# A change to a kernel

A Trainium2 kernel in raw Bass. Each change is traced through the code before it is run; then its result is given, and at the end why.

## The inputs

From the reference program:

~~~python
D_MODEL = 1024
BATCH = 1
SEQ = 256
DEPTH = 2
FOX_HEADS = 8
FOX_HEAD_DIM = 64
FOX_WIDTH = FOX_HEADS * FOX_HEAD_DIM
MLA_HEADS = 8
MLA_NOPE_DIM = 64
MLA_ROPE_DIM = 32
MLA_V_DIM = 64
MLA_WIDTH = MLA_HEADS * MLA_V_DIM
D_MIX = FOX_WIDTH + MLA_WIDTH
Q_LORA_RANK = 256
KV_LORA_RANK = 128
ROPE_THETA = 10000.0
IN_WIDTH = 3 * FOX_WIDTH + FOX_HEADS + Q_LORA_RANK + KV_LORA_RANK + MLA_ROPE_DIM
Q_BLOCK = 128
N_GROUPS = 8
EXPERTS_PER_GROUP = 4
N_EXPERTS = N_GROUPS * EXPERTS_PER_GROUP
TOP_K_IN_GROUP = 2
D_EXPERT = 256
EXPERT_BLOCK = 128
NORM_EPS = 1e-6
MIX_WIDTH = D_MODEL // 2
RET_HEAD_DIM = 128
RET_HEADS = MIX_WIDTH // RET_HEAD_DIM
RET_CHUNK = 128
ROPE_BASE = 10000.0
RWKV_HEAD_DIM = 64
RWKV_HEADS = MIX_WIDTH // RWKV_HEAD_DIM
DECAY_LORA = 64
AAA_LORA = 64
GATE_LORA = 128
CONV_WIDTH = 3
N_BRANCHES = 3
RET_COLS = 4 * MIX_WIDTH
RWKV_COLS = 3 * MIX_WIDTH + DECAY_LORA + AAA_LORA + GATE_LORA
CONV_COLS = 3 * MIX_WIDTH
N_GROUPS_2 = 4
TOP_K = 2
def setup_inputs(seed=0):
    out = dict(first_inputs(seed))
    for name, value in second_inputs(seed + 1).items():
        if name != "x":
            out[name + "_2"] = value
    return out
def setup_inputs(seed=0):
    import zlib
    import numpy as np
    out = dict(_drawn_inputs(seed))
    spreads = {}
    factors = {'q_norm': 2.889,
     'norm1_g_2': 3.206,
     'norm2_g_2': 3.994,
     'final_norm_g_2': 8.601,
     'b_ada_2': 2.672,
     'b_gate_2': 8.0,
     'ret_gn_g_2': 8.0,
     'rwkv_k_k_2': 17.804,
     'rwkv_gn_g_2': 29.979,
     'b_router_group_2': 22.755,
     'b_router_expert_2': 7.081}
    for name, (base, spread) in spreads.items():
        noise = np.random.default_rng([zlib.crc32(name.encode()), seed]).standard_normal(out[name].shape)
        drawn = base * np.exp(spread * noise) if base else spread * noise
        out[name] = __import__('jax').numpy.asarray(drawn.astype(out[name].dtype))
    for name, factor in factors.items():
        out[name] = (out[name] * factor).astype(out[name].dtype)
    return out
~~~

## The kernel

This version passes the check below. Parts that the changes do not touch are left out, as marked.

~~~python
from contextlib import ExitStack
import numpy as np
import concourse.bass as bass
from concourse import mybir
F32 = mybir.dt.float32
I32 = mybir.dt.int32
ALU = mybir.AluOpType
ACT = mybir.ActivationFunctionType
AX = mybir.AxisListType.X
P = 128
L = 2
T = 256
TT = T // P
D = 1024
KT = D // P
# ... lines 16 to 31 left out
RING = 6
SLOT = 4096
# ... lines 34 to 52 left out
        freq = np.float32(10000.0) ** (-np.arange(half, dtype=np.float32) / np.float32(half))
        put(f"freq{half}", np.tile(freq.astype(np.float32)[None, :], (P, 1)))
    lg = np.log1p(-np.exp2(-5.0 - np.arange(RH, dtype=np.float32))).astype(np.float32)
    rel = (p[None, :] - p[:, None]).astype(np.float32)
    scale = np.float32(P ** -0.5)
    put("ret_in", np.stack([np.where(rel >= 0, np.exp(lg[h] * np.maximum(rel, 0)), 0) * scale for h in range(RH)], 1))
    put("ret_k", np.exp(lg[None, :] * (P - 1 - p[:, None])) * scale)
    put("ret_q", np.exp(lg[None, :] * (p[:, None] + 1.0)))
    same = p[:, None] // CH == p[None, :] // CH
    put("before", same & (p[:, None] < p[None, :]))
    put("upto", same & (p[:, None] <= p[None, :]))
    put("after", same & (p[:, None] > p[None, :]))
    put("chunk", p[:, None] // CH == np.arange(NCH)[None, :])
    put("iota", np.tile(np.arange(1.0, 33.0)[None, :], (P, 1)))
    put("start", np.tile((np.arange(T) % CH == 0)[None, :], (P, 1)))
    put("inner", np.tile((np.arange(T) % CH != 0)[None, :], (P, 1)))
    return np.ascontiguousarray(np.concatenate(cols, 1))
CONST_TABLE = constants()
VEC1, VEC2, VECG = {}, {}, {}
VEC1_PARTS = [("attn_norm", 8), ("q_norm", 2), ("kv_norm", 1), ("fox_out_norm", 4), ("mla_out_norm", 4), ("ffn_norm", 8)]
VEC2_PARTS = [("norm1_g_2", 8), ("norm2_g_2", 8), ("b_ada_2", 48), ("ret_gn_g_2", 4), ("rwkv_mu_2", 14), ("rwkv_w0_2", 4),
              ("rwkv_a0_2", 4), ("rwkv_k_k_2", 4), ("rwkv_k_a_2", 4), ("rwkv_r_k_2", 4), ("rwkv_gn_g_2", 4),
              ("conv_w_2", 12), ("b_gate_2", 24)]
VECG_PARTS = [("final_norm", 8), ("final_norm_g_2", 8)]
for _table, _parts in ((VEC1, VEC1_PARTS), (VEC2, VEC2_PARTS), (VECG, VECG_PARTS)):
    _at = 0
    for _name, _n in _parts:
        _table[_name] = (_at, _at + _n)
        _at += _n
N1 = sum(n for _, n in VEC1_PARTS)
N2 = sum(n for _, n in VEC2_PARTS)
NV = sum(n for _, n in VECG_PARTS)
R1_N, R2_N = NG1 + NE, NG2 + NE
# ... lines 86 to 92 stand in the diff
    with ctx:
        def sb(name, shape, dt=F32):
            return ctx.enter_context(nc.sbuf_tensor(name, shape, dt))
        owners, layer_sems = [ctx], []
        def sem(name):
            s = owners[-1].enter_context(nc.semaphore(name))
            layer_sems.append(s)
            return s
        def step(eng, s):
            count = [0]
            def run(ins):
                count[0] += 1
                ins.then_inc(s, 1)
                eng.wait_ge(s, count[0])
            return run
        ring = sb("ring", [P, RING, SLOT])
        hT = sb("hT", [P, KT, T])
        xnT = sb("xnT", [P, KT, T])
        cst = sb("cst", [P, CONST_TABLE.shape[1]])
        vec = sb("vec", [P, max(N1, N2)])
        vecg = sb("vecg", [P, NV])
        row = sb("row", [1, 64])
        small = sb("small", [P, SMALL1])
        rope_tab = sb("rope_tab", [P, 2, TT, ROPE // 2])
        ret_tab = sb("ret_tab", [P, 2, TT, P // 2])
        arena = sb("arena", [P, 17920])
        mod = sb("mod", [P, 6 * KT])
        mod_sums = sb("mod_sums", [P, L, 6 * KT])
        gains = sb("gains", [P, 2, KT])
        offs = sb("offs", [P, 112], I32)
        meta = sb("meta", [P, 2], I32)
        spare = sb("spare", [P, 2])
        pc = sb("pc", [P, MT, TT * NCH])
# ... lines 126 to 138 left out
        def ar(at, *shape, n=P):
            size = int(np.prod(shape))
            v = arena[0:n, at:at + size]
            if len(shape) == 2:
                v = v.rearrange("p (a b) -> p a b", a=shape[0])
            if len(shape) == 3:
                v = v.rearrange("p (a b c) -> p a b c", a=shape[0], b=shape[1])
            return v
        sets = [dict(loaded=[sem(f"w_loaded{i}_{s}") for s in range(RING)], used=sem(f"w_used{i}"), vec_in=sem(f"vec_in{i}")) for i in range(2)]
        turn = [0]
        def w_loaded(s):
            return sets[turn[0]]["loaded"][s]
        def w_used():
            return sets[turn[0]]["used"]
        def load(sp, n, src, width=SLOT):
            if n >= RING:
                sp.wait_ge(w_used(), n - RING + 1)
            sp.dma_start(ring[:, n % RING, 0:width], src).then_inc(w_loaded(n % RING), 16)
        def load_early(sp, n, src, width=SLOT):
            sp.dma_start(ring[:, n, 0:width], src).then_inc(sets[1 - turn[0]]["loaded"][n], 16)
        def arrived(pe, n):
            pe.wait_ge(w_loaded(n % RING), 16 * (n // RING + 1))
        def chunk(n, kt, width):
            return ring[:, n % RING, 0:kt * width].rearrange("p (k w) -> p k w", k=kt)
        def vectors_early(sp, model, l, i):
            vec_in = sets[i]["vec_in"]
            if model == 1:
                parts = ((vec[:, 0:N1], "vec1"), (row[:, 0:HEADS], "row1"), (small[:], "small1"))
            else:
                parts = ((vec[:, 0:N2], "vec2"), (row[:, 0:R2_N], "row2"), (small[:, 0:SMALL2], "small2"))
            for dest, name in parts:
                sp.dma_start(dest, dram[name][l]).then_inc(vec_in, 16)
        def first_chunks(model, l):
            if model == 1:
                return [(dram["w_in1"][l, n], SLOT) for n in range(3)] + [(dram["w_rest1"][l], KT * REST)] + [(dram["w_o1"][l, n], SLOT) for n in range(2)]
            return [(dram["w_conv2"][l, n], SLOT) for n in range(3)] + [(dram["w_in2"][l, n + 4], SLOT) for n in range(3)]
# ... lines 175 to 193 stand in the diff
            s_dve = sem("setup_dve")
            angles = sem("angles_ready")
            pos_i = arena[:, 0:2 * TT].bitcast(I32)
            pos_f = ar(8, 2 * TT)
            turns = ar(16, 2, TT, 80)
            turns_i = arena[:, 400:400 + 320].bitcast(I32)
            ang = ar(800, 2, TT, 80)
            ang2 = ar(1200, 2, TT, 80)
            neg = ar(1600, 2, TT, 80)
            half = (ROPE // 2, P // 2)
            with nc.Block() as block:
                @block.sync
                def _(sp):
                    sp.dma_start(cst[:], dram["consts"]).then_inc(in_loaded, 16)
                    sp.dma_start(hT[:], dram["x"]).then_inc(x_loaded, 16)
                    sp.dma_start(vecg[:], dram["vecg"]).then_inc(in_loaded, 16)
                    sp.dma_start(pos_i[:, 0:TT], dram["positions"]).then_inc(in_loaded, 16)
                    sp.dma_start(pos_i[:, TT:2 * TT], dram["positions_2"]).then_inc(in_loaded, 16)
                    sp.dma_start(c_all, dram["c_row"]).then_inc(c_loaded, 16)
                    vectors_early(sp, 1, 0, 0)
                    for n, (src, width) in enumerate(first_chunks(1, 0)[0:4]):
                        load(sp, n, src, width)
                @block.vector
                def _(dve):
                    then = step(dve, s_dve)
                    dve.wait_ge(in_loaded, 64)
                    then(nc.vector.tensor_copy(pos_f, pos_i))
                    for a in (ang, ang2):
                        then(nc.vector.memset(a, 0.0))
                    for w in range(2):
                        for t in range(TT):
                            then(nc.vector.tensor_scalar(ang[:, w, t, 0:half[w]], K(f"freq{half[w]}"),
# ... lines 226 to 249 left out
                def _(act):
                    act.wait_ge(c_loaded, 16)
                    nc.scalar.activation(c_all, c_all, ACT.Silu)
# ... lines 253 to 259 left out
        def norm_sems(tag):
            return tuple(sem(f"{tag}_{n}") for n in ("added", "sq", "sum", "root"))
        def norm_squares(act, sems, b, known=False):
            added, sq_ready, sum_ready, root_ready = sems
# ... lines 264 to 269 left out
            nc.scalar.activation(rstd, b[:, 0:T], ACT.Sqrt, scale=1.0 / D, bias=EPS).then_inc(root_ready, 1)
        def norm_sums(pe, sems, b, ks=range(KT)):
            added, sq_ready, sum_ready, root_ready = sems
# ... lines 273 to 276 left out
                    last.then_inc(sum_ready, 1)
        def norm_rstd(dve, sems):
            added, sq_ready, sum_ready, root_ready = sems
            dve.wait_ge(root_ready, 1)
            nc.vector.reciprocal(rstd, rstd)
        def norm_scale(dve, scaled, gain, dest):
            for k in range(KT):
                last = nc.vector.scalar_tensor_tensor(dest[:, k, :], hT[:, k, :], gain[:, k:k + 1], rstd, ALU.mult, ALU.mult)
                if scaled is not None:
                    last.then_inc(scaled, 1)
        def norm_shift(act, scaled, shifted, shift):
            for k in range(KT):
                act.wait_ge(scaled, k + 1)
                nc.scalar.activation(xnT[:, k, :], xnT[:, k, :], ACT.Identity, bias=shift[:, k:k + 1]).then_inc(shifted, 1)
        fqT, fkT = ar(0, 4, T), ar(1024, 4, T)
        fv = ar(2048, TT, MW)
        rest = ar(3072, TT, REST)
        latn = ar(3920, TT, QR + KVR)
        cqT, ckvT = ar(4688, 2, T), ar(5200, T)
        qS = ar(5456, TT, HEADS * QKD).rearrange("p t (h d) -> p t h d", d=QKD)
        kS = ar(6992, TT, HEADS * QKD).rearrange("p t (h d) -> p t h d", d=QKD)
        vS = ar(8528, TT, MW)
        qmT, kmT = ar(9552, HEADS, T, n=QKD), ar(11600, HEADS, T, n=QKD)
        mixT = ar(13648, KT, T)
        lf = ar(15696, TT, HEADS)
        uq = small[:, 0:2 * UQ_N].rearrange("p (k n) -> p k n", k=2)
        ukv = small[:, 2 * UQ_N:2 * UQ_N + UKV_N]
        wr1 = small[:, 2 * UQ_N + UKV_N:SMALL1].rearrange("p (k n) -> p k n", k=KT)
        def moe1_chunk(l, n):
            return dram["w_exp1"][l, n - MOE1]
        def project1(l, ada):
            scaled = sem("n1a_scaled")
            places = (4096, 8192)
# ... lines 310 to 317 stand in the diff
                    for n in range(MOE1, MOE1 + 4):
                        load(sp, n, moe1_chunk(l, n))
                @block.tensor
                def _(pe):
                    for n in range(2):
                        arrived(pe, n)
                        w = chunk(n, KT, MW)
                        for j in range(4):
                            for k in range(KT):
                                if n == 0 and j == 0:
                                    pe.wait_ge(scaled, k + 1)
                                last = nc.tensor.matmul(bank[2 * n + j // 2][:, T * (j % 2):T * (j % 2) + T], w[:, k, P * j:P * j + P],
                                                        xnT[:, k, :], start=k == 0, stop=k == KT - 1)
                        last.then_inc(w_used(), 1)
                    for n, width in ((2, MW), (3, REST)):
                        arrived(pe, n)
                        w = chunk(n, KT, width)
                        for t in range(TT):
                            o = bank[2 * n + t]
                            for k in range(KT):
                                last = nc.tensor.matmul(o[:, 0:width], xnT[:, k, P * t:P * t + P], w[:, k, :],
                                                        start=k == 0, stop=k == KT - 1)
                                if k == 0 and n == 3:
                                    nc.tensor.matmul(o[:, 0:HEADS], K("ones", 1), row[0:1, 0:HEADS], start=False, stop=False)
                        last.then_inc(w_used(), 1)
                dests = [fqT[:, 0:2], fqT[:, 2:4], fkT[:, 0:2], fkT[:, 2:4], fv[:, 0], fv[:, 1], rest[:, 0], rest[:, 1]]
                @block.scalar
                def _(act):
                    for b in (0, 2, 4, 6):
                        act.wait_ge(w_used(), b // 2 + 1)
                        nc.scalar.copy(dests[b], bank[b][:, 0:REST if b == 6 else 512])
                @block.vector
                def _(dve):
                    dve.wait_ge(sets[turn[0]]["vec_in"], 48)
# ... lines 352 to 359 stand in the diff
            for o, a, b in ((tmp[0], x1, cos), (tmp[1], x2, sin), (tmp[2], x2, cos)):
                nc.vector.tensor_tensor(o, a, b, ALU.mult)
            then(nc.vector.tensor_tensor(tmp[3], x1, sin, ALU.mult))
            nc.vector.tensor_tensor(x1, tmp[0], tmp[1], ALU.subtract)
            then(nc.vector.tensor_tensor(x2, tmp[2], tmp[3], ALU.add))
        def latents():
            sq_ready, ms_ready, root_ready, lat_ready, turned, lat_T, q_ready, kv_ready, kv_ready2, q_in_sbuf, forget_e, forget_l = (
                sem(f"lat_{n}") for n in ("sq", "ms", "root", "lat", "turned", "T", "q", "kv", "kv2", "qsb", "fe", "fl"))
            s_dve = sem("lat_dve")
            junk = ar(9552, QR)
            ss = ar(15712, 4)
            e = ar(15720, TT, HEADS)
            kr = rest[:, :, REST - ROPE:REST]
            kr1, kr2 = kr[:, :, 0:ROPE // 2], kr[:, :, ROPE // 2:ROPE]
            tmp = [ar(9900 + 256 * i, TT, HEADS * ROPE // 2).rearrange("p t (h d) -> p t h d", h=HEADS) for i in range(4)]
            tmpk = [ar(9900 + 32 * i, TT, ROPE // 2) for i in range(4)]
            fl = rest[:, :, 0:HEADS]
            with nc.Block() as block:
                @block.scalar
                def _(act):
                    for i in range(4):
                        t, lo, n = i % 2, (HEADS, HEADS + QR)[i // 2], (QR, KVR)[i // 2]
                        nc.scalar.activation(junk[:, 0:n], rest[:, t, lo:lo + n], ACT.Square, accum_out=ss[:, i:i + 1]).then_inc(sq_ready, 1)
                        act.wait_ge(sq_ready, i + 1)
                    act.wait_ge(ms_ready, 1)
                    nc.scalar.activation(ss, ss, ACT.Sqrt).then_inc(root_ready, 1)
                    act.wait_ge(forget_e, 1)
                    nc.scalar.activation(e, e, ACT.Exp, scale=-1.0).then_inc(forget_l, 1)
                    act.wait_ge(forget_l, 1)
                    nc.scalar.activation(e, e, ACT.Ln, bias=1.0).then_inc(forget_l, 1)
                    for t in range(TT):
                        act.wait_ge(q_ready, t + 1)
                        for g in range(2):
# ... lines 393 to 443 left out
        def turn_qk():
            turned = sem("qk_turned")
# ... lines 446 to 464 left out
        def attention():
            NH = 2 * HEADS
            COLS = P + T
            z_free, decay_ready, scores_ready, z_ready, top_ready, e_ready, r_ready, p_ready, p_turned, pT_ready, out_ready, out_taken = (
                sem(f"att_{n}") for n in ("zfree", "decay", "scores", "z", "top", "e", "r", "p", "turned", "pT", "out", "taken"))
            s_dve = sem("att_dve")
# ... lines 471 to 485 left out
            with nc.Block() as block:
# ... lines 487 to 555 left out
                        if i < NH:
                            softmax(i)
                        if 1 <= i <= NH:
                            finish(i - 1)
                        if i + 2 < HEADS:
                            decays(i + 2)
                        if i >= 4 and i % 2 == 0:
                            take((i - 4) // 2)
                @block.scalar
                def _(act):
                    def exps(h):
                        act.wait_ge(top_ready, h + 1)
                        for t, (a, b) in enumerate(parts):
                            nc.scalar.activation(zb[h % 3][:, a:b], zb[h % 3][:, a:b], ACT.Exp, bias=top[h % 2][:, t:t + 1],
                                                 accum_out=tot[h % 2][:, t:t + 1]).then_inc(e_ready, 1)
                    def to_sbuf(h):
                        act.wait_ge(p_turned, h + 1)
                        if h >= 2:
                            act.wait_ge(out_ready, h - 1)
                        nc.scalar.copy(pT[h % 2], bank[2 + h % 2][:, 0:COLS]).then_inc(pT_ready, 1)
                    for i in range(NH + 1):
                        if i < NH:
                            exps(i)
                        if i >= 1:
                            to_sbuf(i - 1)
        def head_rms_out(l, ada):
            sq_ready, sums_ready, log_ready, rstd_ready, mix_ready, proj_ready = (
                sem(f"mix_{n}") for n in ("sq", "sums", "log", "rstd", "ready", "proj"))
            norms = norm_sems("n1b")
            heads = ar(4096, KT, T)
            places = (0, 6144)
            out_bank = lambda j: bank[(4, 5, 6, 7, 1, 2, 3, 4)[j]]
            gain = vec[:, VEC1["fox_out_norm"][0]:VEC1["mla_out_norm"][1]]
# ... lines 589 to 596 stand in the diff
                def _(act):
                    nc.scalar.preload_act_table_set("natural_log_exp_and_others")
                    for b in range(4):
                        act.wait_ge(sums_ready, b + 1)
                        nc.scalar.activation(heads[:, 2 * b:2 * b + 2, :], bank[b][:, :].rearrange("p (a t) -> p a t", a=2), ACT.Ln, scale=1.0 / HD, bias=EPS).then_inc(log_ready, 1)
                        act.wait_ge(log_ready, b + 1)
                        nc.scalar.activation(heads[:, 2 * b:2 * b + 2, :], heads[:, 2 * b:2 * b + 2, :], ACT.Exp, scale=-0.5).then_inc(rstd_ready, 1)
                    norm_squares(act, norms, bank[0])
                @block.tensor
                def _(pe):
                    for b in range(4):
                        pe.wait_ge(sq_ready, b + 1)
                        nc.tensor.matmul(bank[b][:, :], K("blk64"), heads[:, 2 * b:2 * b + 2, :], start=True, stop=True).then_inc(sums_ready, 1)
                    for n in range(4, 6):
                        arrived(pe, n)
                        w = chunk(n, KT, MW)
                        for j in range(4):
                            if n == 5 and j == 3:
                                pe.wait_ge(norms[0], 1)
                            for k in range(KT):
                                if n == 4 and j == 0:
                                    pe.wait_ge(mix_ready, k + 1)
                                last = nc.tensor.matmul(out_bank(4 * (n - 4) + j)[:, 0:T], w[:, k, P * j:P * j + P], mixT[:, k, :],
                                                        start=k == 0, stop=k == KT - 1)
                            last.then_inc(w_used() if j == 3 else proj_ready, 1)
                            if n == 5 and j >= 2:
                                norm_sums(pe, norms, bank[0], range(4 * (j - 2), 4 * (j - 2) + 4))
                @block.vector
                def _(dve):
                    for b in range(4):
                        nc.vector.tensor_tensor(heads[:, 2 * b:2 * b + 2, :], mixT[:, 2 * b:2 * b + 2, :], mixT[:, 2 * b:2 * b + 2, :], ALU.mult).then_inc(sq_ready, 1)
                    for j in range(KT):
                        dve.wait_ge(rstd_ready, j // 2 + 1)
                        nc.vector.scalar_tensor_tensor(mixT[:, j, :], mixT[:, j, :], gain[:, j:j + 1], heads[:, j, :], ALU.mult,
                                                       ALU.mult).then_inc(mix_ready, 1)
# ... lines 632 to 639 stand in the diff
                                dve.wait_ge(w_used(), n + 1)
                            nc.vector.tensor_tensor(hT[:, j, :], hT[:, j, :], out_bank(j)[:, 0:T], ALU.add).then_inc(norms[0], 1)
                    norm_rstd(dve, norms)
        qt, kt_, vt = (ar(1024 * i, TT, MW) for i in range(3))
        sgT = ar(3072, MT, T)
        mixed = ar(4096, 14, T)
        rT, kT, vT = (ar(4096 + 1024 * i, MT, T) for i in range(3))
        lowT = ar(7168, 2, T)
        convT = [ar(7680 + 1024 * i, MT, T) for i in range(3)]
        y_ret, y_rwkv, y_conv = (ar(10752 + 1024 * i, MT, T) for i in range(3))
        lora_wa, lora_g = small[:, 0:MW], small[:, MW:2 * MW]
        wr2 = small[:, 2 * MW:2 * MW + KT * R2_N].rearrange("p (k n) -> p k n", k=KT)
        def load2(sp, l, n):
            if n < RWKV:
                load(sp, n, dram["w_conv2"][l, n - CONV])
            elif n < LORA:
                load(sp, n, dram["w_in2"][l, n - RWKV + 4])
            elif n == LORA:
                load(sp, n, dram["w_low2"][l], KT * 2 * P)
            elif n < MERGE:
                load(sp, n, dram["w_in2"][l, n - RET])
            elif n < OUT2:
                load(sp, n, dram["w_merge2"][l, n - MERGE])
            elif n < MOE2:
                load(sp, n, dram["w_o2"][l, n - OUT2])
            else:
                load(sp, n, dram["w_exp2"][l, n - MOE2])
        qd, kd = ar(15872, RH, P), ar(16384, RH, P)
        def halves(x):
            v = x.rearrange("p t (h d) -> p t h d", h=RH)
            return v[:, :, :, 0:64], v[:, :, :, 64:P]
        def project2(l):
            s_dve = sem("p2_dve")
            before = ar(13824, 14, T)
            mu, cw = V2("rwkv_mu_2"), V2("conv_w_2")
            taken = [sem("p2_act_taken"), sem("p2_dve_taken")]
            scaled, shifted = sem("n2a_scaled"), sem("n2a_shifted")
# ... lines 677 to 687 left out
            with nc.Block() as block:
                @block.sync
                def _(sp):
                    for n in range(RING, MERGE + RING):
# ... lines 692 to 724 left out
                def _(dve):
# ... lines 726 to 757 left out
                    then(nc.vector.tensor_tensor(mod[:], mod_sums[:, l, :], V2("b_ada_2"), ALU.add))
# ... lines 759 to 772 left out
        def retention(l):
            turned, qk_ready, s_ready, st_ready, o_ready, o_taken = (sem(f"ret_{n}") for n in ("turned", "qk", "s", "st", "o", "taken"))
# ... lines 775 to 818 left out
        def head_norm(tag, y, sq, sums, n, eps, gain, finish):
            mean_ready, flat, sq_ready, var_ready, log_ready, rstd_ready = (sem(f"{tag}_{x}") for x in ("mean", "flat", "sq", "var", "log", "rstd"))
            s_dve = sem(f"{tag}_dve")
# ... lines 822 to 860 left out
        def rwkv_inputs():
            low_ready, lora_ready, s_ready, a_ready, kk_ready, sq_ready, ss_ready, ms_ready, log_ready, kn_ready, cum_ready, ex_in, rk_ready, rk_sum = (
                sem(f"wkv_{n}") for n in ("low", "lora", "s", "a", "kk", "sq", "ss", "ms", "log", "kn", "cum", "exin", "rk", "rksum"))
            s_dve = sem("wkv_dve")
# ... lines 865 to 870 left out
            with nc.Block() as block:
                @block.scalar
                def _(act):
                    nc.scalar.preload_act_table(ACT.Sigmoid)
                    nc.scalar.activation(lowT[0:64, 0, :], lowT[0:64, 0, :], ACT.Tanh).then_inc(low_ready, 1)
                    nc.scalar.activation(lowT[:, 1, :], lowT[:, 1, :], ACT.Sigmoid).then_inc(low_ready, 1)
                    act.wait_ge(kk_ready, 1)
                    nc.scalar.activation(sq, khT, ACT.Square).then_inc(sq_ready, 1)
                    for j in range(MT):
                        act.wait_ge(lora_ready, 1)
                        nc.scalar.activation(wT[:, j, :], bank[j // 2][:, T * (j % 2):T * (j % 2) + T], ACT.Sigmoid, bias=V2("rwkv_w0_2")[:, j:j + 1]).then_inc(s_ready, 1)
                    for j in range(MT):
                        act.wait_ge(lora_ready, 2)
                        nc.scalar.activation(aT[:, j, :], bank[2 + j // 2][:, T * (j % 2):T * (j % 2) + T], ACT.Sigmoid, bias=V2("rwkv_a0_2")[:, j:j + 1]).then_inc(a_ready, 1)
# ... lines 885 to 949 left out
        def rwkv_turn():
            turned = sem("wkvt_turned")
# ... lines 952 to 974 left out
        def rwkv_solve():
            mats, masked, akv_ready, x_ready, sq_done, pow_ready, x_prod, fin_ready, fin_taken, y_set = (
                sem(f"sol_{n}") for n in ("mats", "masked", "akv", "x", "sqr", "pow", "xprod", "fin", "taken", "yset"))
            s_dve = sem("sol_dve")
# ... lines 979 to 1079 left out
        def rwkv_chain():
            gh_ready, gh_taken, next_ready, state_ready, y_ready, y_taken = (
                sem(f"chn_{n}") for n in ("gh", "taken", "next", "state", "y", "ytaken"))
            s_dve = sem("chn_dve")
# ... lines 1084 to 1120 left out
                    pe.wait_ge(y_taken, NCH)
                    products(1, 1)
                    chain(1)
                @block.vector
                def _(dve):
                    then = step(dve, s_dve)
                    nc.vector.memset(S[0], 0.0).then_inc(state_ready, 1)
                    blocks = K("blk64").unsqueeze(1).broadcast_to([P, 2, P])
                    for t in range(TT):
                        if t:
                            dve.wait_ge(state_ready, NCH * t + 1)
                        for f in range(2):
                            dve.wait_ge(gh_ready, 2 * t + f + 1)
                            for c in range(NCH):
                                o = bank[4 * f + c][:, :].rearrange("p (q k s) -> p q k s", q=2, k=2)
                                nc.vector.tensor_tensor(G[f][:, :, c, :], o[:, :, 0, :], blocks, ALU.mult)
                                last = nc.vector.tensor_tensor(H[f][:, :, c, :], o[:, :, 1, :], blocks, ALU.mult)
                            then(last)
                            nc.vector.tensor_tensor(H[f], H[f], pc[:, 2 * f:2 * f + 2, NCH * t:NCH * t + NCH].unsqueeze(3).broadcast_to([P, 2, NCH, P]), ALU.mult)
                            flat = G[f].rearrange("p q c s -> p (q c) s")
                            nc.vector.tensor_tensor(flat, flat, K("ident").unsqueeze(1).broadcast_to([P, 2 * NCH, P]), ALU.add).then_inc(gh_taken, 1)
                        dve.wait_ge(gh_taken, 2 * t + 2)
                        for c in range(NCH):
                            n = NCH * t + c
                            dve.wait_ge(next_ready, n + 1)
                            for q in range(4):
                                last = nc.vector.scalar_tensor_tensor(S[(n + 1) % 2][:, q, :], s_bank[:, P * q:P * q + P], pc[:, q, n:n + 1], H[q // 2][:, q % 2, c, :], ALU.mult, ALU.add)
                            last.then_inc(state_ready, 1)
                            dve.wait_ge(y_ready, n + 1)
                            ys = y_rwkv[:, :, P * t + CH * c:P * t + CH * c + CH]
                            nc.vector.tensor_tensor(ys, ys, y_bank[:, 0:4 * CH].rearrange("p (q s) -> p q s", q=4), ALU.add).then_inc(y_taken, 1)
        merged = ar(14848, KT, T)
# ... lines 1153 to 1165 stand in the diff
                        n = MERGE + 3 * i
                        for d in range(KT):
                            m = KT * i + d
                            if d % 4 == 0:
                                arrived(pe, n + d // 4)
                            if m >= 8:
                                pe.wait_ge(taken, m - 7)
                            w = chunk(n + d // 4, KT, MW)
                            for k in range(KT):
                                last = nc.tensor.matmul(bank[m % 8][:, 0:T], w[:, k, P * (d % 4):P * (d % 4) + P], xnT[:, k, :], start=k == 0, stop=k == KT - 1)
                            if d % 4 == 3:
                                last.then_inc(w_used(), 1)
                            if d == 0:
                                arrived(pe, n + 2)
                            w = chunk(n + 2, MT, D)
                            for k in range(MT):
                                last = nc.tensor.matmul(bank[m % 8][:, T:2 * T], w[:, k, P * d:P * d + P], ys[i][:, k, :], start=k == 0, stop=k == MT - 1)
# ... lines 1183 to 1188 stand in the diff
                            if d < KT - 1:
                                act.wait_ge(pair_ready, (KT - 1) * i + d + 1)
                            else:
                                act.wait_ge(w_used(), MERGE + 3 * i + 3)
                            if m >= 4:
                                act.wait_ge(taken, m - 3)
                            nc.scalar.activation(sg[:, m % 4, :], bank[m % 8][:, 0:T], ACT.Sigmoid, bias=V2("b_gate_2")[:, m:m + 1]).then_inc(gate_ready, 1)
# ... lines 1196 to 1203 stand in the diff
                        else:
                            nc.vector.tensor_tensor(tmp[:, m % 2, :], sg[:, m % 4, :], bank[m % 8][:, T:2 * T], ALU.mult).then_inc(taken, 1)
                            dve.wait_ge(taken, m + 1)
                            then(nc.vector.tensor_tensor(merged[:, d, :], merged[:, d, :], tmp[:, m % 2, :], ALU.add))
        def project_out2(l):
            proj_ready = sem("o2_proj")
            out_bank = lambda d: bank[(0, 1, 2, 3, 5, 6, 7, 0)[d]]
            norms = norm_sems("n2b")
            with nc.Block() as block:
                @block.sync
                def _(sp):
                    for n in range(MOE2 + 4, MOE2 + RING):
                        load2(sp, l, n)
                @block.tensor
                def _(pe):
                    for n in range(OUT2, OUT2 + 2):
                        arrived(pe, n)
                        w = chunk(n, KT, MW)
                        for j in range(4):
                            if n > OUT2 and j == 3:
                                pe.wait_ge(norms[0], 1)
                            for k in range(KT):
                                last = nc.tensor.matmul(out_bank(4 * (n - OUT2) + j)[:, 0:T], w[:, k, P * j:P * j + P], merged[:, k, :],
                                                        start=k == 0, stop=k == KT - 1)
                            last.then_inc(w_used() if j == 3 else proj_ready, 1)
                        norm_sums(pe, norms, bank[4], range(2) if n == OUT2 else range(2, KT))
                @block.scalar
                def _(act):
                    norm_squares(act, norms, bank[4])
                @block.vector
                def _(dve):
                    for d in range(KT):
                        if d % 4 < 3:
                            dve.wait_ge(proj_ready, d // 4 * 3 + d % 4 + 1)
                        else:
                            dve.wait_ge(w_used(), OUT2 + d // 4 + 1)
# ... lines 1240 to 1253 left out
        xtok = ar(0, TT, D)
# ... lines 1255 to 1257 left out
        Yw = ar(4608, D)
# ... lines 1259 to 1263 left out
        def moe(tag, feed, n0, f, wr, ng, bias_row, gain, shift, gate_col, after):
# ... lines 1265 to 1270 left out
            logits_ready, gs_ready, ge_ready, zs_ready, ze_ready, tok_turned, tok_taken, sel_ready, rank_ready, tables_ready = (
                sem(f"{tag}_{n}") for n in ("logits", "gs", "ge", "zs", "ze", "turned", "ttaken", "sel", "rank", "tables"))
            s_dve = sem(f"{tag}_dve")
            scaled, lgT_ready, lg_turned = (sem(f"{tag}_{n}") for n in ("scaled", "lgT", "lgturned"))
            shifted = sem(f"{tag}_shifted") if shift is not None else scaled
            norms = norm_sems("nx")
            onehot_ready, low_gathered, high_gathered, low_taken, high_taken, silu_ready, hid_made, hid_turned, hidT_ready, gw_ready, gw_turned, gwT_ready, y1_done, y1_taken, y0_taken, sum_ready = (
                sem(f"{tag}_{n}") for n in ("onehot", "xlow", "xhigh", "xlowtaken", "xhightaken", "silu", "hid", "hidturned", "hidT", "gw", "gwturned", "gwT", "y1", "y1taken", "y0taken", "sum"))
# ... lines 1279 to 1295 left out
            def slot(n):
                return (n0 + n) % RING
# ... lines 1298 to 1303 left out
            with nc.Block() as block:
                @block.sync
                def _(sp):
                    def fetch(q, n):
                        sp.dma_start(ring[:, slot(n), :], feed(q, n)).then_inc(w_loaded(slot(n)), 16)
                    for n in range(RING, per_turn):
                        sp.wait_ge(w_used(), n0 + n - RING + 1)
# ... lines 1311 to 1314 left out
                    if per_turn == RING:
                        for q in range(1, NQ):
                            last_item = sp.value_load(offs[0:1, LAST_AT + q - 1:LAST_AT + q], min_val=0, max_val=ITEMS * per_turn)
                            for n in range(RING):
# ... lines 1319 to 1321 left out
                    else:
                        n_items = items(sp)
                        with sp.Fori(1, n_items) as it:
                            q = sp.value_load(offs[0:1, bass.ds(QUAD_AT + it, 1)], min_val=0, max_val=NQ - 1)
                            for n in range(per_turn):
                                sp.wait_ge(w_used(), it * per_turn + (n0 + n - RING + 1))
                                fetch(q, n)
                        past_end = n_items * per_turn
                    if after:
                        ahead = first_chunks(*after)
                        for n in range(RING):
                            sp.wait_ge(w_used(), past_end + (n0 + n - RING + 1))
                            load_early(sp, slot(n), *ahead[slot(n)])
                @block.tensor
                def _(pe):
# ... lines 1337 to 1383 left out
                    def item(it, more, first_item=False):
                        if first_item:
                            loads = 0
                        elif per_turn == RING:
                            loads = pe.value_load(offs[0:1, bass.ds(LOADS_AT + it, 1)], min_val=0, max_val=16 * NQ)
                        else:
                            loads = it * (16 * per_turn // RING)
                        def here(n):
                            pe.wait_ge(w_loaded(slot(n)), loads + 16 * ((n0 + n) // RING + 1))
# ... lines 1393 to 1423 left out
                        for j in range(ft):
                            n = n_gu + j
                            here(n)
                            for half, o in ((1, y1_bank), (0, y0_bank)):
                                for e in range(QUAD):
                                    at = D * e + MW * half
# ... lines 1430 to 1444 left out
                def _(act):
# ... lines 1446 to 1469 left out
                    def item(it, more):
# ... lines 1471 to 1478 left out
                        nc.scalar.copy(Yw[:, MW:D], y1_bank[:, :]).then_inc(y1_taken, 1)
# ... lines 1480 to 1618 left out
        def store():
            scaled, stored = sem("nf2_scaled"), sem("out_stored")
# ... lines 1621 to 1631 left out
        for l in range(L):
            with ExitStack() as stack:
                owners.append(stack)
                layer_sems.clear()
                ada = ada_sems()
                project1(l, ada)
# ... lines 1638 to 1640 left out
                head_rms_out(l, ada)
                moe("e1", lambda q, n: dram["w_exp1"][l, 6 * q + n], MOE1, F1, wr1, NG1, None, V1("ffn_norm"), None, None, (1, 1) if l + 1 < L else (2, 0))
# ... lines 1643 to 1645 left out
        for l in range(L):
            with ExitStack() as stack:
# ... lines 1648 to 1659 left out
                moe("e2", lambda q, n: dram["w_exp2"][l, q * 12 + n], MOE2, F2, wr2, NG2, row[0:1, 0:R2_N], gains[:, 1, :], mod[:, 24:32], mod[:, 40:48], (2, l + 1) if l + 1 < L else None)
# ... lines 1661 to 1674 left out
def by_rows(w):
    l, ne, k, n = w.shape
    kk = SLOT // (4 * n)
    w = w.reshape(l, ne // 4, 4, k // (kk * P), kk, P, n)
    return np.moveaxis(w, (2, 3, 4, 5), (5, 2, 4, 3)).reshape(l, ne // 4, k // (kk * P), P, SLOT)
def packed(parts, inputs, layered=True):
    return np.concatenate([columns(inputs[n].reshape(L, -1) if layered else inputs[n].reshape(-1)) for n, _ in parts], -1)
def layouts(i):
# ... lines 1683 to 1689 left out
    a["row1"] = i["b_f"].reshape(L, 1, HEADS)
# ... lines 1691 to 1694 left out
    a["w_exp1"] = np.concatenate([by_rows(np.concatenate([i["w_gate"], i["w_up"]], -1)), by_rows(i["w_down"])], 2).reshape(L, -1, P, SLOT)
    w2 = i["w_in_2"]
    a["vec2"] = packed(VEC2_PARTS, i)
    a["row2"] = np.concatenate([i["b_router_group_2"], i["b_router_expert_2"]], -1).reshape(L, 1, R2_N)
    ada = i["w_ada_2"].reshape(L, D, -1, 4, P)
    a["w_ada2"] = np.moveaxis(ada, 1, -1).swapaxes(2, 3).reshape(L, -1, P, SLOT)
    a["c_row"] = np.broadcast_to(i["c_2"].reshape(1, D), (P, D))
# ... lines 1702 to 1704 left out
    gates = in_chunks(i["w_gate_2"]).reshape(L, 3, 2, P, SLOT)
    a["w_merge2"] = np.concatenate([gates, tiled(i["w_branch_2"])[:, :, None]], 2).reshape(L, 9, P, SLOT)
# ... lines 1707 to 1709 left out
    a["w_exp2"] = np.concatenate([by_rows(i[f"w_exp_{n}_2"]) for n in ("gate", "up", "down")], 2).reshape(L, -1, P, SLOT)
    return {k: np.ascontiguousarray(v) for k, v in a.items()}
def kernel(**inputs):
# ... lines 1713 to 1716 left out
    dram = {n: nc.dram_tensor(f"in_{n}", a.shape, mybir.dt.from_np(a.dtype), kind="ExternalInput").ap() for n, a in arrays.items()}
    out = nc.dram_tensor("out", (P, KT, T), F32, kind="ExternalOutput").ap()
    build(nc, dram, out)
    r = run_bass_kernel_spmd(nc, [{f"in_{n}": a for n, a in arrays.items()}], core_ids=[0])
    y = np.asarray(r.results[0]["out"])
    return np.ascontiguousarray(np.moveaxis(y, 0, 1).reshape(D, T).T).reshape(1, T, D)
~~~

## The check

Each version is built for the chip and then run in the instruction-level simulator with its race detector on. The run must end, and the outputs must be finite and agree with the reference within bounds. A version can fail by a data race, a semaphore race, a deadlock, NaN or inf, wrong values, a read of memory that it has not written, or a refusal by the build. The simulator fills memory that was never written with NaN and refuses most reads of bytes that still belong to an earlier tile.

## Change 1, to the kernel above

~~~diff
--- before.py
+++ after.py
@@ -86,7 +86,7 @@
 SMALL1 = 2 * UQ_N + UKV_N + KT * R1_N
 SMALL2 = 2 * MW + KT * R2_N
 CONV, RWKV, LORA, RET, MERGE, OUT2, MOE2 = 0, 3, 6, 7, 11, 20, 22
-ADA1, ADA2 = 8, 4
+ADA_CHUNKS, ADA_P1, ADA_HEADS = 12, 4, 2
 MOE1 = 6
 def build(nc, dram, out):
     ctx = ExitStack()
@@ -175,19 +175,21 @@
         c_all = ar(15744, D)
         def ada_sems():
             return [sem(f"ada_in{i}") for i in range(2)], sem("ada_used")
-        def ada_load(sp, sems, l, i, places):
+        def ada_load(sp, sems, l, ch, i, places):
             ada_in, ada_used = sems
             if i >= 2:
                 sp.wait_ge(ada_used, i - 1)
-            sp.dma_start(ar(places[i % 2], SLOT), dram["w_ada2"][l, i]).then_inc(ada_in[i % 2], 16)
-        def ada_dots(dve, sems, l, i, places):
+            sp.dma_start(ar(places[i % 2], SLOT), dram["w_ada2"][l, ch]).then_inc(ada_in[i % 2], 16)
+        def ada_dots(dve, sems, l, ch, i, places, c, js=range(4)):
             ada_in, ada_used = sems
-            dve.wait_ge(ada_in[i % 2], 16 * (i // 2 + 1))
-            for j in range(4):
+            if js[0] == 0:
+                dve.wait_ge(ada_in[i % 2], 16 * (i // 2 + 1))
+            for j in js:
                 w = ar(places[i % 2] + D * j, D)
-                last = nc.vector.scalar_tensor_tensor(w, w, 1.0, c_all, ALU.mult, ALU.mult,
-                                                      accum_out=mod_sums[:, l, 4 * i + j:4 * i + j + 1])
-            last.then_inc(ada_used, 1)
+                last = nc.vector.scalar_tensor_tensor(w, w, 1.0, c, ALU.mult, ALU.mult,
+                                                      accum_out=mod_sums[:, l, 4 * ch + j:4 * ch + j + 1])
+            if j == 3:
+                last.then_inc(ada_used, 1)
         def setup():
             in_loaded, x_loaded, c_loaded = sem("in_loaded"), sem("x_loaded"), sem("c_loaded")
             sums = norm_sems("n1a0")
@@ -310,8 +312,8 @@
             with nc.Block() as block:
                 @block.sync
                 def _(sp):
-                    for i in range(ADA1):
-                        ada_load(sp, ada, l, i, places)
+                    for i in range(ADA_P1):
+                        ada_load(sp, ada, 0, ADA_P1 * l + i, i, places)
                     if l == 0:
                         for n in range(4, 6):
                             load(sp, n, *first_chunks(1, 0)[n])
@@ -352,8 +354,8 @@
                     norm_scale(dve, scaled, V1("attn_norm"), xnT)
                     for b in (1, 3, 5, 7):
                         if b < 7:
-                            for i in ((0, 1, 2), (3, 4, 5), (6, 7))[b // 2]:
-                                ada_dots(dve, ada, l, i, places)
+                            for i in ((0, 1), (2,), (3,))[b // 2]:
+                                ada_dots(dve, ada, 0, ADA_P1 * l + i, i, places, c_all)
                         dve.wait_ge(w_used(), b // 2 + 1)
                         nc.vector.tensor_copy(dests[b], bank[b][:, 0:REST if b == 7 else 512])
         def rotate(then, x1, x2, cos, sin, tmp):
@@ -589,8 +591,8 @@
             with nc.Block() as block:
                 @block.sync
                 def _(sp):
-                    for i in range(ADA1, ADA1 + ADA2):
-                        ada_load(sp, ada, l, i, places)
+                    for i in range(ADA_HEADS):
+                        ada_load(sp, ada, 0, L * ADA_P1 + ADA_HEADS * l + i, ADA_P1 + i, places)
                     for n in range(MOE1 + 4, MOE1 + 6):
                         load(sp, n, moe1_chunk(l, n))
                 @block.scalar
@@ -632,8 +634,9 @@
                     for n in range(4, 6):
                         for i in range(4):
                             j = 4 * (n - 4) + i
-                            if j in (0, 1, 3, 5):
-                                ada_dots(dve, ada, l, ADA1 + (0, 1, 3, 5).index(j), places)
+                            if j in (1, 3):
+                                a = j // 2
+                                ada_dots(dve, ada, 0, L * ADA_P1 + ADA_HEADS * l + a, ADA_P1 + a, places, c_all)
                             if i < 3:
                                 dve.wait_ge(proj_ready, 3 * (n - 4) + i + 1)
                             else:
@@ -1153,13 +1156,24 @@
         def merge(l):
             pair_ready, gate_ready, taken, s_dve = sem("mrg_pair"), sem("mrg_gate"), sem("mrg_taken"), sem("mrg_dve")
             ys = (y_ret, y_rwkv, y_conv)
+            ada, c_in, c_ready = ada_sems(), sem("mrg_c"), sem("mrg_cready")
+            ahead = l + 1 < L
+            places, c_raw, c_now = (512, 4608), ar(8704, D), ar(9728, D)
             sg = ar(13824, 4, T)
             tmp = ar(0, 2, T)
             with nc.Block() as block:
                 @block.sync
                 def _(sp):
+                    if ahead:
+                        sp.dma_start(c_raw, dram["c_row"]).then_inc(c_in, 16)
                     for n in range(MERGE + RING, OUT2 + RING):
+                        if ahead:
+                            i = n - MERGE - RING
+                            ada_load(sp, ada, l + 1, i, i, places)
                         load2(sp, l, n)
+                    if ahead:
+                        for i in range(OUT2 - MERGE, ADA_CHUNKS):
+                            ada_load(sp, ada, l + 1, i, i, places)
                 @block.tensor
                 def _(pe):
                     for i in range(3):
@@ -1183,6 +1197,9 @@
                             last.then_inc(w_used() if d == KT - 1 else pair_ready, 1)
                 @block.scalar
                 def _(act):
+                    if ahead:
+                        act.wait_ge(c_in, 16)
+                        nc.scalar.activation(c_now, c_raw, ACT.Sigmoid).then_inc(c_ready, 1)
                     for i in range(3):
                         for d in range(KT):
                             m = KT * i + d
@@ -1196,8 +1213,14 @@
                 @block.vector
                 def _(dve):
                     then = step(dve, s_dve)
+                    if ahead:
+                        dve.wait_ge(c_ready, 1)
+                        then(nc.vector.tensor_tensor(c_now, c_now, c_raw, ALU.mult))
                     for m in range(3 * KT):
                         d = m % KT
+                        if ahead and 2 <= m:
+                            i = m // 2
+                            ada_dots(dve, ada, l + 1, i, i, places, c_now, range(2 * (m % 2), 2 * (m % 2) + 2))
                         dve.wait_ge(gate_ready, m + 1)
                         if m < KT:
                             nc.vector.tensor_tensor(merged[:, d, :], sg[:, m % 4, :], bank[m % 8][:, T:2 * T], ALU.mult).then_inc(taken, 1)
~~~

### Trace

1. Hunks in diff order.
- Constants: `ADA_CHUNKS, ADA_P1, ADA_HEADS = 12, 4, 2` replace 8 and 4.
- `ada_load` and `ada_dots`: chunk `ch` is split from turn `i`. The operand is now `c`. A subset `js` is allowed, with the wait only if `js[0] == 0` and the increment only if `j == 3`.
- `project1` sync: 4 chunks per layer, all of model-2 layer 0.
- `project1` vector: dots grouped (0,1), (2,), (3,).
- `head_rms_out` sync and vector: 2 chunks per layer, at j = 1 and 3.
- `merge` setup and sync: new semaphores, two 4096-column places at 512 and 4608, `c_raw` at 8704, `c_now` at 9728, and loads of 12 chunks of layer l+1.
- `merge` scalar: a Sigmoid from `c_raw` to `c_now`.
- `merge` vector: a product into `c_now`, then half a chunk of dots per m from m = 2.

2. Coverage of layer 0. `ADA_P1 * l + i` gives chunks 0..3 for l=0 and 4..7 for l=1. `L * ADA_P1 + ADA_HEADS * l + a` gives 8,9 and 10,11. All 12 chunks fill `mod_sums[:, 0, 0:48]`. The row index passed is 0 in loads and dots alike. This closes.

3. Semaphores of model 1. Turns 0..3 run in `project1`. Load 2 waits `ada_used` 1, load 3 waits 2. Dots 0..3 wait 16, 16, 32, 32 and raise `ada_used` to 4. In `head_rms_out` turn 4 waits 3 and turn 5 waits 4, both already met. Dots 4 waits `ada_in[0]` at 16*3 = 48, which is loads 0, 2 and 4. Dots 5 waits 48 on `ada_in[1]`. At j=1, `a = 0`; at j=3, `a = 1`. Closed.

4. Does the head area collide? Places (0, 6144) cover 0..4096 and 6144..10240. `heads` covers 4096..6144, and `mixT` starts at 13648. `c_all` is at 15744, past `lf` (15696..15712), `ss` (to 15716) and `e` (15720..15736). Nothing overlaps.

5. Space in `merge`. `tmp` is 0..512, places are 512..4608 and 4608..8704, `c_raw` 8704..9728, `c_now` 9728..10752. `y_ret` begins at 10752 and `y_conv` ends at 13824. `sg` is 13824..14848 and `merged` 14848..16896. Adjacent ranges touch but do not overlap. The arena does not grow.

6. `c_now`. The DMA into `c_raw` raises `c_in` to 16; the scalar queue waits for it, then runs Sigmoid with `.then_inc(c_ready, 1)`. The vector queue does `dve.wait_ge(c_ready, 1)` and multiplies under `then`, which waits for completion. The result is c * sigmoid(c), the value `ACT.Silu` gives. Both operands are F32 in SBUF with 128 partitions, legal for VectorE. Closed.

7. Can the interleaved sync queue deadlock? The order is ada_load k, then load2(17+k), for k = 0..8, then ada_load 9..11. `load2(n)` waits `w_used` at n-5.
- ada 1 follows load2(17), `w_used` 12, met at PE m=3. Dots 1 is at m=2 and PE m=3 needs no `taken`.
- Middle: ada 5 follows load2(21), `w_used` 16, PE m=15, which needs `taken` 8. Dots 5 begins at m=10 with `taken` at 10.
- ada 8 follows load2(24), `w_used` 19, PE m=23, which needs `taken` 16. Dots 8 begins at m=16, with `taken` at 16.
- ada 9 follows load2(25), `w_used` 20, the same PE m=23, while dots 9 is at m=18.
PE's last weights, chunks 17..19, are loaded at k=0..2; k=2 needs only `ada_used` 1. No cycle exists.

8. Which chunks do the merge dots visit? The lines are `if ahead and 2 <= m:` and `i = m // 2`.
- m=0, m=1: skipped.
- m=2: i=1, js 0,1, wait `ada_in[1]` >= 16.
- m=3: i=1, js 2,3, `ada_used` becomes 1.
- m=4: i=2, wait `ada_in[0]` >= 32.
- m=12, 13: i=6.
- m=22, 23: i=11, the last; `ada_used` ends at 11.
Turn 0 is never visited. The loop is the last thing in `merge`, since `def project_out2(l)` follows.

9. Is chunk 0 of layer 1 summed anywhere else? `project1` and `head_rms_out` pass row 0. The only call with row l+1 is this one. So `mod_sums[:, 1, 0:4]` is not written by any printed line. It is read in `project2(1)` by `tensor_tensor(mod[:], mod_sums[:, l, :], V2("b_ada_2"), ALU.add)`. Whether an omitted line fills `mod_sums` is not visible. If none does, NaN enters `mod` in layer 1 of model 2.

10. Does skipping turn 0 disturb the buffer handshake? `ada_load` for i=0 writes `places[0]`, columns 512..4608, and raises `ada_in[0]`. `ada_load` for i=2 writes the same columns after `sp.wait_ge(ada_used, 1)`. That wait was meant to say that turn 0 had been consumed. The first increment now comes from j=3 of turn 1, at m=3. Turn 1's dots waited only `ada_in[1]` >= 16, which DMA 1 alone meets. The first wait on `ada_in[0]` is for 32 at m=4, which needs DMA 2 to have finished too, so it comes after the second write.

11. Is some other wait on the path a proof that DMA 0 landed? Between them the sync queue waits `w_used` 12 (load2(17)) and 13 (load2(18)). Those come from PE, which waits ring loads, not `ada_in`. `c_in` belongs to another DMA. `gate_ready` and `taken` come from matmul data. None depends on DMA 0.
Both DMAs are issued from the sync queue. The Trainium skill, DMA page under "Two DMAs through the same engine are not ordered", says writes of an earlier DMA need not have finished when a later one completes, and that the completion semaphore is the ordering available. So DMA 0 and DMA 2 are unordered writes of the same 4096 columns, on every schedule. Turn 2's dots could then read chunk 0 bytes.

12. The other turns. Load 3 waits `ada_used` 2, after dots 2, past dots 1 on its own place. Load 4 waits 3, after dots 3, past dots 2. Loads 5 to 11 stand likewise one turn later than needed. Load 11 waits 10, after dots 10, and dots 11 waits `ada_in[1]` at 96. Only the pair 0 and 2 is unprotected. The wait for 32 on `ada_in[0]` cannot be met by one DMA alone, so the count itself is unambiguous.

13. Weighing. Two faults share one cause, the guard `2 <= m` with `i = m // 2`. The unordered overwrite of columns 512..4608 occurs in `merge(0)`. The unwritten `mod_sums[:, 1, 0:4]` is read only later, in `project2(1)`. The race is met first with the race detector on. If the detector takes DMAs of one queue as ordered, the run would instead meet NaN in layer 1. The forecast is a failure, most likely as a data race between the two DMA writes.

Verdict before the run: it fails with a data race (chance of passing: 3 in 100).

### Result

The version read memory that it had not written, or went out of bounds.

~~~text
RuntimeError: Attempt to read data for sbuf tensor mod_sums (id: 18) accessed memory that's partially uninitialized
~~~

## Trying a fix

Step 9 found it, from step 8's list of turns. The tensor `mod_sums` in the message lacks columns 0 to 3 of row 1, because `if ahead and 2 <= m:` skips turn 0. Starting at m = 0 supplies them and also restores the handshake of step 10.

~~~diff
--- before.py
+++ after.py
@@ -1219,5 +1219,5 @@
                     for m in range(3 * KT):
                         d = m % KT
-                        if ahead and 2 <= m:
+                        if ahead:
                             i = m // 2
                             ada_dots(dve, ada, l + 1, i, i, places, c_now, range(2 * (m % 2), 2 * (m % 2) + 2))
~~~

Now m = 0 to 23 covers chunks 0 to 11, so all 48 columns of row 1 are written. `ada_used` reaches 1 only after turn 0 is read, which orders load 2 behind it, and ends at 12. Turn i still starts at m = 2i, so the tightest case, turn 8 after 16 counts of `taken`, still holds. Space is unchanged. A fault hidden by the early stop, in a left-out line, is the remaining risk, and a small one. Chance of passing: 93 in 100.

The patched version passed the check.

The run confirms that turn 0 was the missing piece; no chip ran the patched version. The patch cures the fault: it restores a computation and keeps the whole change, giving up nothing of it. The first two passes of the vector loop now work on chunk 0, each before its own gate product. The other hunks passed only together with this line, so no run proves any of them alone. No printed line shows another place to mend.

## Why change 1 failed

The rule that decides is the stated check: a version can fail by a read of memory that it has not written. Before the change `project1` ran turns 0 to 7 and `head_rms_out` turns 8 to 11, both on row `l`, so each row was filled whole. On a chip the failing version would add the bias to whatever SBUF held, where four columns of dot products belong, whatever the timing.

The trace in hindsight. Steps 8 and 9 found the gap, but step 9 expected "NaN enters `mod`", although the stated check names a read of memory that it has not written as a failure, and here the simulator refused the read of `mod_sums` outright. Step 13 then ranked a race first, and the run reported none.

Step 11 is the false step: "None depends on DMA 0". The Trainium skill's DMA page says that a semaphore increment lands only after every earlier write from that SDMA engine. `ada_load` 0 and 1 move the same [128, 4096] shape from one queue, so by the page's rule both likely use the same 16 engines. Turn 1's dots wait for `ada_in[1]` at 16 and then raise `ada_used` to 1, which releases load 2. On that reading DMA 0 has landed before DMA 2 is issued. Step 11 took only the rule about data writes, and its "on every schedule" was unsupported. Step 12's "Only the pair 0 and 2 is unprotected" and step 13's "Two faults" rest on it.

By what rule the race detector judges this pair is not shown, but the run went past it in `merge(0)` without a report. In the patched version turn 0's dots wait for `ada_in[0]` at 16 before `ada_used` rises, so the question does not arise there.

To carry over. When a reduction is moved into another loop, list every turn its guard and index reach and compare the accumulator columns written with those read later. Before calling two DMA writes unordered, follow the semaphores of the DMAs issued between them on the same engines.
